# A change to a kernel

A Trainium2 kernel in Tile for eight cores. Each change is traced through the code before it is run; then its result is given, and at the end why.

## The inputs

From the reference program:

~~~python
D_MODEL = 1024
BATCH = 1
SEQ = 512
DEPTH = 2
GRID_W = 64
CTX_LEN = 256
HEAD_DIM = 64
N_HEADS = D_MODEL // HEAD_DIM
A_HEADS = 3 * N_HEADS // 8
A_KV = 2
B_HEADS = N_HEADS // 4
C_HEADS = N_HEADS - A_HEADS - B_HEADS
C_KV = 2
MIX_WIDTH = N_HEADS * HEAD_DIM
WINDOW = 128
A_BLOCK = 128
NA_KH = 8
NA_KW = 16
NA_QCOLS = 16
NA_SLAB = NA_QCOLS + NA_KW
C_BLOCK = 128
FFN_HIDDEN = ((8 * D_MODEL + 3 * 256 - 1) // (3 * 256)) * 256
ROPE_THETA = 10000.0
EPS = 1e-6
NEG_INF = -1e30
_IN_WIDTHS = (A_HEADS * HEAD_DIM, A_KV * HEAD_DIM, A_KV * HEAD_DIM,
              B_HEADS * HEAD_DIM, B_HEADS * HEAD_DIM, B_HEADS * HEAD_DIM,
              C_HEADS * HEAD_DIM, C_KV * HEAD_DIM, C_KV * HEAD_DIM)
IN_WIDTH = sum(_IN_WIDTHS)
IN_SPLIT_POINTS = tuple(int(v) for v in np.cumsum(_IN_WIDTHS)[:-1])
kernel_name = 'hymba_style_diffusion_hybrid_block'
_drawn_inputs = setup_float32
def setup_float32(seed: int = 0) -> dict:
    key = jax.random.key(0)
    ks = jax.random.split(key, 17)
    f32 = jnp.float32
    def nrm(k, shape, s):
        return jax.random.normal(k, shape, f32) * s
    return {
        'x': nrm(ks[0], (BATCH, SEQ, D_MODEL), 1.0),
        'c': nrm(ks[1], (BATCH, D_MODEL), 1.0),
        'ctx': nrm(ks[2], (BATCH, CTX_LEN, D_MODEL), 1.0),
        'c_ctx': nrm(ks[3], (D_MODEL,), 1.0),
        'w_mod': nrm(ks[4], (DEPTH, D_MODEL, 6 * D_MODEL), 0.5 * D_MODEL ** -0.5),
        'b_mod': nrm(ks[5], (DEPTH, 6 * D_MODEL), 0.01),
        'norm_attn': 1.0 + nrm(ks[6], (DEPTH, D_MODEL), 0.01),
        'norm_ffn': 1.0 + nrm(ks[7], (DEPTH, D_MODEL), 0.01),
        'w_in': nrm(ks[8], (DEPTH, D_MODEL, IN_WIDTH), D_MODEL ** -0.5),
        'qk_norm': 1.0 + nrm(ks[9], (DEPTH, 6, HEAD_DIM), 0.01),
        'sink': nrm(ks[10], (DEPTH, A_HEADS), 0.5),
        'rpb': nrm(ks[11], (DEPTH, B_HEADS, 2 * NA_KH - 1, 2 * NA_KW - 1), 0.1),
        'w_out': nrm(ks[12], (DEPTH, MIX_WIDTH, D_MODEL), MIX_WIDTH ** -0.5),
        'w_gate': nrm(ks[13], (DEPTH, D_MODEL, FFN_HIDDEN), D_MODEL ** -0.5),
        'w_up': nrm(ks[14], (DEPTH, D_MODEL, FFN_HIDDEN), D_MODEL ** -0.5),
        'w_down': nrm(ks[15], (DEPTH, FFN_HIDDEN, D_MODEL), FFN_HIDDEN ** -0.5),
    }
def setup_float32(seed=0):
    import zlib
    import numpy as np
    out = dict(_drawn_inputs(seed))
    spreads = {}
    factors = {'b_mod': 4.519, 'norm_attn': 8.0, 'norm_ffn': 8.0, 'qk_norm': 8.0, 'sink': 8.0, 'rpb': 8.0}
    for name, (base, spread) in spreads.items():
        noise = np.random.default_rng([zlib.crc32(name.encode()), seed]).standard_normal(out[name].shape)
        drawn = base * np.exp(spread * noise) if base else spread * noise
        out[name] = __import__('jax').numpy.asarray(drawn.astype(out[name].dtype))
    for name, factor in factors.items():
        out[name] = (out[name] * factor).astype(out[name].dtype)
    return out
def setup_inputs():
    return {k: jnp.asarray(v).astype(jnp.bfloat16) for k, v in setup_float32(0).items()}
~~~

## The kernel

This version passes the check below.

~~~python
import numpy as np
import ml_dtypes
import concourse.bass as bass
from concourse import mybir
AF = mybir.ActivationFunctionType
OP = mybir.AluOpType
AX = mybir.AxisListType.X
bf = mybir.dt.bfloat16
f16 = mybir.dt.float16
f32 = mybir.dt.float32
f32r = mybir.dt.float32r
ALL = ("core_a", "core_b", "hbm")
GROUPS = [list(range(8))]
NEG = -1e30
EPS = 1e-6
HT = (128, 128, 96)
def input_shard_spec():
    return {
        "w_gate": (None, None, ALL),
        "w_up": (None, None, ALL),
        "w_down": (None, ALL, None),
    }
def _tables():
    p = np.arange(128)
    d = p % 64
    q = (p // 64) * 64 + 63 - d
    cb = np.zeros((128, 384), np.float32)
    cb[:, 0:128] = np.eye(128)
    cb[:, 128:256] = 1.0
    cb[p, 256 + q] = 1.0
    cf = np.zeros((128, 256), np.float32)
    for m in range(128):
        if m % 64 < 32:
            cf[m + 32, m] = -1.0
        else:
            cf[m - 32, m] = 1.0
    cf[:, 128:256] = (p[:, None] // 64) == (p[None, :] // 64)
    t = np.arange(512)
    inv = 10000.0 ** (-np.arange(16, dtype=np.float32) / 16)
    ang = np.concatenate([(t // 64)[:, None] * inv, (t % 64)[:, None] * inv], -1).astype(np.float32)
    cs = np.zeros((3, 128, 1024), np.float32)
    cs[0, :, :512] = np.cos(ang)[:, d % 32].T
    cs[0, :, 512:] = np.sin(ang)[:, d % 32].T
    cs[1, :, :512] = 1.0
    cs[2] = cs[0]
    c = np.arange(896)
    bb = np.zeros((3, 128, 896), np.float32)
    bb[0] = np.where(np.abs(c[None] - 384 - q[:, None]) <= 128, 0, NEG)
    ws = np.clip(q % 64 - 8, 0, 48)[:, None]
    kc = (c % 64)[None]
    bb[1] = np.where((kc >= ws) & (kc < ws + 16), 0, NEG)
    pc = np.zeros((8, 128, 16), np.float32)
    for r in range(8):
        ty = 0 if r < 3 else (1 if r < 5 else 2)
        for l in range(2):
            pc[r, l * 6 + 2 * ty, l * 2] = 0.125
            pc[r, l * 6 + 2 * ty + 1, l * 2 + 1] = 1.0
            for h in range(2):
                if ty == 0:
                    pc[r, l * 6 + 2 * r + h, 4 + l * 2 + h] = 1.0
                else:
                    pc[r, :, 8 + l * 2 + h] = NEG
        pc[r, :, 12] = 1.0 if ty == 1 else 0.0
    b16 = ml_dtypes.bfloat16
    return cb.astype(b16), np.eye(128).astype(np.float16), cf, cs, bb.astype(b16), pc
def kernel(tc, ins, outs):
    nc = tc.nc
    V, A, T, G = nc.vector, nc.scalar, nc.tensor, nc.gpsimd
    cb_n, i16_n, cf_n, cs_n, bb_n, pc_n = _tables()
    cb_d = nc.inline_tensor(cb_n, "tcb")
    i16_d = nc.inline_tensor(i16_n, "ti16")
    cf_d = nc.inline_tensor(cf_n, "tcf")
    cs_d = nc.inline_tensor(cs_n, "tcs")
    bb_d = nc.inline_tensor(bb_n, "tbb")
    pc_d = nc.inline_tensor(pc_n, "tpc")
    pid = nc.sync.partition_id()
    memo = {}
    def table(vals):
        v = vals[0]
        for i in range(1, 8):
            if vals[i] != vals[i - 1]:
                if i not in memo:
                    memo[i] = pid >= i
                v = memo[i] * (vals[i] - vals[i - 1]) + v
        return v
    Q0 = [0, 128, 256, 640, 768, 1408, 1536, 1664]
    K0 = [384, 384, 448, 896, 1024, 1792, 1792, 1856]
    K1 = [384, 448, 448, 960, 1088, 1792, 1856, 1856]
    V0 = [512, 512, 576, 1152, 1280, 1920, 1920, 1984]
    V1 = [512, 576, 576, 1216, 1344, 1920, 1984, 1984]
    TYPE = [0, 0, 0, 1, 1, 2, 2, 2]
    from contextlib import ExitStack
    with ExitStack() as st:
        st.enter_context(nc.allow_non_contiguous_dma(reason="small tables"))
        P = st.enter_context(tc.sbuf_pool(name="pers", bufs=1))
        W = st.enter_context(tc.sbuf_pool(name="work", bufs=1))
        W2 = st.enter_context(tc.sbuf_pool(name="work2", bufs=2))
        W3 = st.enter_context(tc.sbuf_pool(name="work3", bufs=3))
        W4 = st.enter_context(tc.sbuf_pool(name="work4", bufs=4))
        DR = st.enter_context(tc.tile_pool(name="dram", bufs=1, space=bass.MemoryType.DRAM))
        PS = st.enter_context(tc.psum_pool(name="ps1", bufs=8))
        sync = nc.sync.dma_start
        def bank(dt=f32, n=512):
            return PS.tile([128, n], dt, name="bank", tag="bank")
        def pt(shape, dt, name, tag=None):
            return P.tile(shape, dt, name=name, tag=tag or name)
        st.enter_context(tc.manual_schedule(engines={
            mybir.EngineType.PE, mybir.EngineType.DVE, mybir.EngineType.Activation, mybir.EngineType.SP}))
        A.preload_act_table_set("natural_log_exp_and_others")
        def krows(ap):
            return ap.rearrange("(k p) c -> p k c", p=128)
        crow = pt([16, 128], bf, "crow")
        sync(out=crow[0:8, :], in_=ins["c"][0, :].rearrange("(k p) -> k p", p=128))
        nc.scalar.dma_start(out=crow[8:16, :], in_=ins["c_ctx"][:].rearrange("(k p) -> k p", p=128))
        brow = pt([96, 128], bf, "brow")
        nc.scalar.dma_start(out=brow[:], in_=ins["b_mod"][:, :].rearrange("l (j p) -> (l j) p", p=128))
        grow = pt([32, 128], bf, "grow")
        nc.scalar.dma_start(out=grow[0:16, :], in_=ins["norm_attn"][:, :].rearrange("l (j p) -> (l j) p", p=128))
        nc.scalar.dma_start(out=grow[16:32, :], in_=ins["norm_ffn"][:, :].rearrange("l (j p) -> (l j) p", p=128))
        cb = pt([128, 384], bf, "cb")
        sync(out=cb[:], in_=cb_d[:, :])
        i16 = pt([128, 128], f16, "i16")
        sync(out=i16[:], in_=i16_d[:, :])
        xa = [pt([128, 2, 1024], bf, f"xa{s}", f"x{s}") for s in range(3)]
        wm0 = pt([128, 8, 256], bf, "wm0", "wm0")
        def xsrc(s):
            src = ins["ctx"][0] if s == 2 else ins["x"][0, 256 * s:256 * s + 256]
            return src.rearrange("(t p) d -> p t d", p=128)
        sync(out=xa[2][:], in_=xsrc(2))
        sync(out=wm0[:], in_=krows(ins["w_mod"][0])[:, :, bass.ds(pid * 256, 256)])
        sync(out=xa[0][:], in_=xsrc(0))
        def load_win(l):
            w = pt([128, 8, 384], bf, f"win{l}")
            src = krows(ins["w_in"][l])
            for h in range(2):
                queue(w[:, 4 * h:4 * h + 4, 0:128], src[:, 4 * h:4 * h + 4, bass.ds(table(Q0), 128)])
            for i, tb in enumerate((K0, K1, V0, V1)):
                queue(w[:, :, 128 + 64 * i:192 + 64 * i], src[:, :, bass.ds(table(tb), 64)])
            return w
        pending = []
        def queue(dst, src):
            pending.append((dst, src))
        def feed(gate, n=1):
            for i in range(min(n, len(pending))):
                dst, src = pending.pop(0)
                if i == 0:
                    e = dst
                    while len(e.shape) > 2:
                        e = e[:, 0]
                    V.tensor_copy(e[0:1, 0:1], gate)
                sync(out=dst, in_=src)
        win = [load_win(0)]
        for dst, src in pending[0:2]:
            sync(out=dst, in_=src)
        del pending[0:2]
        pc = pt([128, 16], f32, "pc")
        sync(out=pc[:], in_=pc_d[bass.ds(pid, 1)].rearrange("o p f -> (o p) f"))
        qkrow = pt([12, 64], bf, "qkrow")
        sync(out=qkrow[:], in_=ins["qk_norm"][:, :, :].rearrange("l j d -> (l j) d"))
        sinkc = pt([12, 1], bf, "sinkc")
        sync(out=sinkc[:], in_=ins["sink"][:, :].rearrange("l h -> (l h)").unsqueeze(1))
        rrow = pt([60, 31], bf, "rrow")
        for l in range(2):
            sync(out=rrow[30 * l:30 * l + 30, :],
                 in_=ins["rpb"][l, bass.ds(table([0, 0, 0, 0, 2, 2, 2, 2]), 2)].rearrange("h r j -> (h r) j"))
        queue(xa[1][:], xsrc(1))
        cf = pt([128, 256], f32, "cf")
        queue(cf[:], cf_d[:, :])
        zd = DR.tile([60, 128], bf, name="zd")
        braw = []
        def load_bias(l):
            w = pt([128, 29, 64], bf, f"braw{l}", ("braw", "wm0")[l])
            for up in range(2):
                base = zd[:]
                src = bass.AP(base.tensor, base.offset + (30 * l + 1 - up) * 128,
                              [[1, 64], [128, 29], [1, 64]])
                queue(w[64 * up:64 * up + 64], src)
            braw.append(w)
        cs = pt([128, 1024], f32, "cs")
        queue(cs[:], cs_d[bass.ds(table(TYPE), 1)].rearrange("o p f -> (o p) f"))
        load_bias(0)
        bb = pt([128, 896], bf, "bb")
        queue(bb[:], bb_d[bass.ds(table(TYPE), 1)].rearrange("o p f -> (o p) f"))
        wm1 = pt([128, 8, 512], bf, "wm1", "wm")
        for h in range(2):
            queue(wm1[:, 4 * h:4 * h + 4], krows(ins["w_mod"][0])[:, 4 * h:4 * h + 4, bass.ds(pid * 512 + 2048, 512)])
        xrow = [pt([32, 1024], bf, f"xrow{s}", ("x3", "xr1", "xr2")[s]) for s in range(3)]
        for s, src in ((2, ins["ctx"][0, bass.ds(pid * 32, 32)]), (0, ins["x"][0, bass.ds(pid * 32, 32)]),
                       (1, ins["x"][0, bass.ds(pid * 32 + 256, 32)])):
            queue(xrow[s][:], src)
        def load_out(l):
            w = pt([128, 8, 1024], bf, f"wout{l}", "wout")
            for h in range(8):
                queue(w[:, h, :], ins["w_out"][l, 128 * h:128 * h + 128])
            return w
        def load_ffn(l):
            g = pt([128, 8, 352], bf, f"wg{l}")
            u = pt([128, 8, 352], bf, f"wu{l}")
            for w, n in ((g, "w_gate"), (u, "w_up")):
                for h in range(2):
                    queue(w[:, 4 * h:4 * h + 4], krows(ins[n][l])[:, 4 * h:4 * h + 4])
            d = pt([128, 3, 1024], bf, f"wd{l}")
            for h in range(2):
                queue(d[:, h, :], ins["w_down"][l, 128 * h:128 * h + 128])
            queue(d[0:96, 2, :], ins["w_down"][l, 256:352])
            return g, u, d
        wout = [load_out(0)]
        wffn = [load_ffn(0)]
        I = cb[:, 0:128]
        ONES = cb[:, 128:256]
        J = cb[:, 256:384]
        epsc = pt([128, 1], f32, "epsc")
        V.memset(epsc[:], EPS)
        sg = pt([16, 128], f32, "sg")
        cc_ = pt([16, 128], f32, "cclamp")
        V.tensor_scalar(cc_[:], crow[:], -40.0, None, OP.max)
        A.activation(sg[:], cc_[:], AF.Exp, scale=-1.0)
        A.activation(sg[:], sg[:], AF.Ln, bias=1.0)
        A.activation(sg[:], sg[:], AF.Exp, scale=-1.0)
        sc = pt([16, 128], f32, "sc")
        V.tensor_tensor(sc[:], cc_[:], sg[:], OP.mult)
        sch = pt([16, 128], bf, "sch")
        V.tensor_copy(sch[:], sc[:])
        scl = pt([16, 128], bf, "scl")
        V.tensor_tensor(scl[:], sc[:], sch[:], OP.subtract)
        b = bank()
        T.matmul(b[:, 0:16], lhsT=sch[:], rhs=I[0:16, 0:16], start=True, stop=True)
        T.matmul(b[:, 16:32], lhsT=scl[:], rhs=I[0:16, 0:16], start=True, stop=True)
        sc4 = pt([128, 8, 4], bf, "sc4")
        V.tensor_copy(sc4[:].rearrange("p k (c s) -> p c s k", c=2),
                      b[:, 0:32].rearrange("p (c s k) -> p c s k", c=2, s=2))
        def gather(dst, src, ns, stream):
            with tc.collective(replica_groups=GROUPS, shared_outs=[dst], sems=1, stream=stream) as cc:
                inc = cc.remote_dma_broadcast_einops(dst, src, remote_sem=cc.sems[0], repeat="R p f -> S p R f")
                cc.wait_inc(cc.sems[0], inc, acquire=[dst], expected_ns=ns)
        def a2a(dst, src, pat, ns, stream):
            with tc.collective(replica_groups=GROUPS, shared_outs=[dst], sems=1, stream=stream) as cc:
                inc = cc.remote_dma_broadcast_einops(dst, src, remote_sem=cc.sems[0], rearrange=pat)
                cc.wait_inc(cc.sems[0], inc, acquire=[dst], expected_ns=ns)
        vecs = pt([128, 128], f32, "vecs")
        def modulation(w, nj, tag, l, v0, nfeed=0):
            b = bank()
            for j in range(nj):
                for k in range(8):
                    T.matmul(b[:, 4 * j:4 * j + 4], lhsT=w[:, k, j * 128:(j + 1) * 128], rhs=sc4[:, k, :],
                             start=(k == 0), stop=(k == 7))
            m4 = pt([128, nj, 4], f32, f"m4{tag}")
            V.tensor_copy(m4[:], b[:, 0:4 * nj].rearrange("p (j s) -> p j s", j=nj))
            mine = pt([128, nj, 2], f32, f"mmine{tag}")
            V.tensor_tensor(mine[:], m4[:, :, 0:2], m4[:, :, 2:4], OP.add)
            feed(mine[0:1, 0, 0:1], nfeed)
            allm = pt([128, 8, 2 * nj], f32, f"mall{tag}")
            gather(allm[:], mine[:].rearrange("p j s -> p (j s)"), 1000, "m")
            yield
            mv = pt([128, 2, nj, 8], f32, f"mv{tag}")
            bv = vecs[:, 48 * l + 8 * v0:48 * l + 8 * v0 + 8 * nj].unsqueeze(1).broadcast_to([128, 2, 8 * nj])
            V.tensor_tensor(mv[:].rearrange("p s v d -> p s (v d)"),
                            allm[:].rearrange("p r (j s) -> p s (r j)", s=2), bv, OP.add)
            for v, off in ((1, 96), (4, 112)):
                if v0 <= v < v0 + nj:
                    gv = vecs[:, off + 8 * l:off + 8 * l + 8].unsqueeze(1).broadcast_to([128, 2, 8])
                    V.scalar_tensor_tensor(mv[:, :, v - v0, :], mv[:, :, v - v0, :], 1.0, gv, OP.add, OP.mult)
            for v in range(nj):
                M[l, v0 + v] = mv[:, :, v, :]
            yield
        M = {}
        def mvec(l, s, v):
            return M[l, v][:, s // 2, :]
        def bc(ap, n=32):
            return ap.unsqueeze(2).broadcast_to([128, 8, n])
        def warm(n):
            b = bank()
            for _ in range(n):
                T.matmul(b[:, 0:384], lhsT=ONES, rhs=cb[:, 0:384], start=True, stop=True)
        mod_a = modulation(wm0, 2, "a", 0, 0, 5)
        ss = pt([128, 6], f32, "ss")
        rf = pt([128, 6], f32, "rf")
        xh = [pt([128, 2, 1024], f16, f"xh{s}", ("wg1", "wu1", "wd1")[s]) for s in range(3)]
        h0 = [None] * 3
        def square(s):
            for t in range(2):
                jk = W.tile([128, 1024], bf, name=f"junk{t}", tag=("yo", "junk")[t])
                i = 2 * s + t
                if t:
                    A.activation(jk[:], xa[s][:, t, :], AF.Square, accum_out=ss[:, i:i + 1])
                else:
                    V.tensor_tensor_reduce(jk[:], xa[s][:, t, :], xa[s][:, t, :], 1.0, 0.0, OP.mult, OP.add,
                                           accum_out=ss[:, i:i + 1])
        def rstd(s):
            c2 = slice(2 * s, 2 * s + 2)
            A.activation(rf[:, c2], ss[:, c2], AF.Ln, scale=1.0 / 1024, bias=epsc[:, 0:1])
            A.activation(rf[:, c2], rf[:, c2], AF.Exp, scale=-0.5)
        def scale(s):
            for t in range(2):
                i = 2 * s + t
                V.tensor_scalar(xh[s][:, t, :], xa[s][:, t, :], rf[:, i:i + 1], None, OP.mult)
        hb = {}
        def flip(s):
            hb[s] = []
            for d4 in range(2):
                b = bank(f16, 1024)
                for dd in range(4):
                    for t in range(2):
                        o = 256 * dd + 128 * t
                        T.transpose(b[:, o:o + 128], xh[s][:, t, 512 * d4 + 128 * dd:512 * d4 + 128 * dd + 128], i16[:])
                hb[s].append(b)
        def first_h(s):
            h0[s] = W4.tile([128, 8, 256], f16, name=f"h0{s}", tag="hg")
            for d4 in range(2):
                b = hb[s][d4]
                for dd in range(4):
                    k = 4 * d4 + dd
                    gn, sh = mvec(0, s, 1)[:, k:k + 1], mvec(0, s, 0)[:, k:k + 1]
                    if d4:
                        A.activation(h0[s][:, k, :], b[:, 256 * dd:256 * dd + 256], AF.Identity, scale=gn, bias=sh)
                    else:
                        V.tensor_scalar(h0[s][:, k, :], b[:, 256 * dd:256 * dd + 256], gn, sh, OP.mult, OP.add)
        square(2)
        rstd(2)
        scale(2)
        next(mod_a)
        b = bank()
        T.matmul(b[:, 0:96], lhsT=brow[:], rhs=I[0:96, 0:96], start=True, stop=True)
        T.matmul(b[:, 96:128], lhsT=grow[:], rhs=I[0:32, 0:32], start=True, stop=True)
        flip(2)
        square(0)
        V.tensor_copy(vecs[:], b[:, 0:128])
        warm(3)
        rstd(0)
        scale(0)
        selb = pt([12, 8], bf, "selb")
        G.tensor_copy(selb[:], pc[0:12, 0:8])
        qk2 = pt([12, 2, 64], bf, "qk2")
        G.tensor_copy(qk2[:], qkrow[:].unsqueeze(1).broadcast_to([12, 2, 64]))
        sk2 = pt([12, 128], bf, "sk2")
        G.tensor_copy(sk2[:], sinkc[:].broadcast_to([12, 128]))
        gq = pt([128, 4], f32, "gq")
        sink = pt([128, 4], f32, "sinkt")
        nsink = pt([128, 4], f32, "nsink")
        def small_vectors():
            b = bank()
            T.matmul(b[:, 0:4], lhsT=qk2[:].rearrange("p a b -> p (a b)"), rhs=selb[:, 0:4], start=True, stop=True)
            T.matmul(b[:, 4:8], lhsT=sk2[:], rhs=selb[:, 4:8], start=True, stop=True)
            V.tensor_copy(gq[:], b[:, 0:4])
            V.tensor_tensor(sink[:], b[:, 4:8], pc[:, 8:12], OP.add)
            V.tensor_scalar(nsink[:], sink[:], -1.0, None, OP.mult)
        Qz = [[pt([128, 256], f32r, f"Qz{s}{j}") for j in range(2)] for s in range(3)]
        for s in range(3):
            G.memset(Qz[s][0][64:128, :].bitcast(f32), 0.0)
            G.memset(Qz[s][1][0:64, :].bitcast(f32), 0.0)
        Kh = [pt([128, 768], f32r, f"Kh{j}") for j in range(2)]
        KROW = (64, 0)
        for j in range(2):
            G.memset(Kh[j][64 - 64 * j:128 - 64 * j, :].bitcast(f32), 0.0)
            G.memset(Kh[j][KROW[j]:KROW[j] + 1, :].bitcast(f32), 1.0)
        Vt = pt([128, 6, 2, 65], f16, "Vt")
        G.memset(Vt[:, :, :, 64:65], 1.0)
        zt = pt([60, 128], bf, "zt")
        G.memset(zt[:], 0.0)
        G.tensor_scalar(zt[:, 48:79], rrow[:], pc[0:60, 12:13], None, OP.mult)
        sync(out=zd[:], in_=zt[:])
        bias = []
        def make_bias(l):
            bt = pt([128, 2, 896], bf, f"bias{l}")
            for h in range(2):
                (V if l else G).tensor_tensor(bt[:, h, :], braw[l][:, 15 * h:15 * h + 14, :].rearrange("p r c -> p (r c)"), bb[:], OP.add)
            bias.append(bt)
        Rm = pt([128, 128], f32r, "Rm")
        BLK = pt([128, 128], f32r, "BLK")
        xT = [pt([128, 8, 32], f32, f"xT{s}") for s in range(3)]
        def load_residual():
            for s in (2, 0, 1):
                b = bank(bf, 1024)
                for k in range(8):
                    T.transpose(b[:, 32 * k:32 * k + 32], xrow[s][:, 128 * k:128 * k + 128], I[0:32, 0:32])
                A.copy(xT[s][:].rearrange("p a b -> p (a b)"), b[:, 0:256])
        H = [None] * 3
        def norm_gather(l, s, vg):
            gain, shift = mvec(l, s, vg + 1), mvec(l, s, vg)
            sq = W2.tile([128, 8, 32], bf, name="sq")
            A.activation(sq[:], xT[s][:], AF.Square)
            gx = W2.tile([128, 8, 32], f32, name="gx")
            V.tensor_tensor(gx[:], xT[s][:], bc(gain), OP.mult)
            yield
            b = bank()
            for k in range(8):
                T.matmul(b[:, 0:32], lhsT=ONES, rhs=sq[:, k, :], start=(k == 0), stop=(k == 7))
            rs = W2.tile([128, 32], f32, name="rs")
            A.activation(rs[:], b[:, 0:32], AF.Ln, scale=1.0 / 1024, bias=epsc[:, 0:1])
            A.activation(rs[:], rs[:], AF.Exp, scale=-0.5)
            yield
            V.tensor_tensor(gx[:], gx[:], rs[:].unsqueeze(1).broadcast_to([128, 8, 32]), OP.mult)
            h = W2.tile([128, 8, 32], f16, name="h")
            V.tensor_tensor(h[:], gx[:], bc(shift), OP.add)
            hg = W4.tile([128, 8, 8, 32], f16, name="hg", tag="hg")
            gather(hg[:].rearrange("p r k t -> p r (k t)"), h[:].rearrange("p k t -> p (k t)"), 3000, f"s{s}")
            H[s] = hg
        def rhs_of(hg, k):
            return hg[:, k, :] if len(hg.shape) == 3 else hg[:, :, k, :]
        def proj(l, o, hg, c0):
            for k in range(8):
                T.matmul(o, lhsT=win[l][:, k, c0:c0 + 128], rhs=rhs_of(hg, k), start=(k == 0), stop=(k == 7))
        def qkv(l, s, hg, only_kv=False):
            a0 = 256 if only_kv else 0
            sl = slice(a0, 512)
            b = bank()
            if not only_kv:
                proj(l, b[:, 0:256], hg, 0)
            proj(l, b[:, 256:512], hg, 128)
            sq = W2.tile([128, 512], f32r, name="qsq")
            tg = W2.tile([128, 512], f32r, name="tg")
            def square_heads():
                A.activation(sq[:, sl], b[:, sl], AF.Square)
            def gain_heads():
                for w in range(1 if only_kv else 0, 2):
                    o, i, g = tg[:, 256 * w:256 * w + 256], b[:, 256 * w:256 * w + 256], gq[:, 2 * l + w:2 * l + w + 1]
                    if l == 0 and s != 1:
                        V.tensor_scalar(o, i, g, None, OP.mult)
                    else:
                        A.activation(o, i, AF.Identity, scale=g)
            if l == 0 and s == 2:
                gain_heads()
                square_heads()
            else:
                square_heads()
                gain_heads()
            yield
            bv = bank()
            proj(l, bv[:, 0:256], hg, 256)
            vf = W2.tile([128, 256], f16, name="vf")
            A.copy(vf[:], bv[:, 0:256])
            yield
            b2 = bank()
            T.matmul(b2[:, sl], lhsT=BLK[:], rhs=sq[:, sl], start=True, stop=True)
            rs = W2.tile([128, 512], f32, name="qrs")
            A.activation(rs[:, sl], b2[:, sl], AF.Ln, scale=1.0 / 64, bias=epsc[:, 0:1])
            A.activation(rs[:, sl], rs[:, sl], AF.Exp, scale=-0.5)
            y = tg[:].bitcast(f32)
            if s < 2:
                b3 = bank()
                T.matmul(b3[:, sl], lhsT=Rm[:], rhs=tg[:, sl], start=True, stop=True)
                nw = 1 if only_kv else 2
                def r3(ap):
                    return ap.rearrange("p (w t) -> p w t", w=nw)
                def tb(c):
                    return cs[:, c + 256 * s:c + 256 * s + 256].unsqueeze(1).broadcast_to([128, nw, 256])
                t1 = W2.tile([128, 512], f32, name="rt1")
                V.tensor_tensor(r3(t1[:, sl]), r3(y[:, sl]), tb(0), OP.mult)
                t2 = W.tile([128, 512], f32, name="rt2")
                V.tensor_tensor(r3(t2[:, sl]), r3(b3[:, sl]), tb(512), OP.mult)
                V.tensor_tensor(t1[:, sl], t1[:, sl], t2[:, sl], OP.add)
                y = t1[:]
            yield
            bt = bank(f16, 1024)
            for t in range(2):
                T.transpose(bt[:, 128 * t:128 * t + 128], vf[:, 128 * t:128 * t + 128], i16[:])
            V.tensor_copy(Vt[:, 2 * s:2 * s + 2, :, 0:64], bt[:, 0:256].rearrange("p (t h d) -> p t h d", t=2, h=2))
            for j in range(2):
                p = slice(64 * j, 64 * j + 64)
                V.tensor_tensor(Kh[j][p, 256 * s:256 * s + 256], y[p, 256:512], rs[p, 256:512], OP.mult)
            if only_kv:
                return
            yield
            for j in range(2):
                p = slice(64 * j, 64 * j + 64)
                V.tensor_tensor(Qz[s][j][p, :], y[p, 0:256], rs[p, 0:256], OP.mult)
        FEEDS = ({(1, 0): 4, (1, 1): 3}, {(0, 0): 1, (0, 1): 2, (1, 0): 2, (1, 1): 2})
        KEYS = ((0, 1, 2, 3, 4, 5), (0, 1, 2, 3, 4, 5), (4, 5))
        def clear_rows():
            for s in range(2):
                for j in range(2):
                    V.memset(Qz[s][j][KROW[j]:KROW[j] + 1, :].bitcast(f32), 0.0)
        PTs, pss, oAs = {}, {}, [None] * 3
        def head(l, s, j):
            keys = KEYS[s]
            nk = len(keys)
            sk = 2 * l + j
            nm = W4.tile([128, 2, 2], f32, name="nm")
            ng = W4.tile([128, 2], bf, name="ng")
            qs = [Qz[s][j][:, 128 * t:128 * t + 128] for t in range(2)]
            def scores(o, t, ks):
                T.matmul(o, lhsT=qs[t], rhs=Kh[j][:, 256 * ks:256 * ks + 256], start=True, stop=(ks == 2))
                if ks < 2:
                    c = 384 - 256 * s - 128 * t + 256 * ks
                    T.matmul(o, lhsT=J, rhs=bias[l][:, j, c:c + 256], start=False, stop=True)
            if s < 2:
                for t in range(2):
                    b = bank()
                    scores(b[:, 0:256], t, 0)
                    scores(b[:, 256:512], t, 2)
                    V.tensor_reduce(nm[:, 0, t:t + 1], b[:], AX, OP.max, negate=True)
                yield
            b = bank()
            for t in range(2):
                scores(b[:, 256 * t:256 * t + 256], t, 1 if s < 2 else 2)
            V.tensor_reduce(nm[:, 1, :], b[:].rearrange("p (t k) -> p t k", t=2), AX, OP.max, negate=True)
            if s < 2:
                V.scalar_tensor_tensor(ng[:], nm[:, 0, :], nsink[:, sk:sk + 1], nm[:, 1, :], OP.min, OP.min)
            else:
                V.tensor_scalar(ng[:], nm[:, 1, :], nsink[:, sk:sk + 1], None, OP.min)
            feed(nm[0:1, 1, 0:1], FEEDS[l].get((s, j), 0))
            yield
            rb = bank()
            kr = slice(KROW[j], KROW[j] + 1)
            for t in range(2):
                T.matmul(rb[kr, 128 * t:128 * t + 128], lhsT=ng[:, t:t + 1], rhs=I, start=True, stop=True)
            yield
            (A.copy if s == 2 or (s, j) == (0, 0) else V.tensor_copy)(Qz[s][j][kr, :], rb[kr, 0:256])
            yield
            PT = W3.tile([128, 6, 256], f16, name="PT")
            for k2 in range(nk // 2):
                b = bank()
                for kk in range(2):
                    k = keys[2 * k2 + kk]
                    o = b[:, 256 * kk:256 * kk + 256]
                    T.matmul(o, lhsT=Kh[j][:, 128 * k:128 * k + 128], rhs=Qz[s][j][:], start=True, stop=(k >= 4))
                    if k < 4:
                        for t in range(2):
                            c = 384 - 256 * s - 128 * t + 128 * k
                            T.matmul(o[:, 128 * t:128 * t + 128], lhsT=bias[l][:, j, c:c + 128], rhs=J,
                                     start=False, stop=(t == 1))
                A.activation(PT[:, 2 * k2:2 * k2 + 2, :].rearrange("p a b -> p (a b)"), b[:], AF.Exp)
            ps_ = W2.tile([128, 2], f32, name=f"psk{j}")
            A.activation(ps_[:], ng[:], AF.Exp, bias=sink[:, sk:sk + 1])
            pss[s, j] = ps_
            PTs[s, j] = PT
        def values(l, s):
            keys = KEYS[s]
            nk = len(keys)
            O = W2.tile([128, 2, 2, 64], f16, name="O")
            b = bank()
            for j in range(2):
                for t in range(2):
                    o = b[:, 65 * (2 * j + t):65 * (2 * j + t) + 65]
                    for ki, k in enumerate(keys):
                        T.matmul(o, lhsT=PTs[s, j][:, ki, 128 * t:128 * t + 128], rhs=Vt[:, k, j, :],
                                 start=(ki == 0), stop=(ki == nk - 1))
            ov = b[:, 0:260].rearrange("p (j t d) -> p j t d", j=2, d=65)
            rc = W2.tile([128, 2, 2], f32, name="rc")
            for j in range(2):
                V.tensor_tensor(rc[:, j, :], ov[:, j, :, 64], pss[s, j][:], OP.add)
            V.reciprocal(rc[:], rc[:])
            for j in range(2):
                V.tensor_tensor(O[:, :, j, :], ov[:, j, :, 0:64], rc[:, j, :].unsqueeze(2).broadcast_to([128, 2, 64]), OP.mult)
            yield
            b = bank(f16, 1024)
            for t in range(2):
                T.transpose(b[:, 128 * t:128 * t + 128], O[:, t].rearrange("p j d -> p (j d)"), i16[:])
            oT = W2.tile([128, 256], f16, name="oT")
            V.tensor_copy(oT[:], b[:, 0:256])
            oA = W2.tile([128, 8, 32], f16, name="oA")
            a2a(oA[:], oT[:], "R p (S f) -> S p R f", 2000, f"s{s}")
            oAs[s] = oA
        def out_proj(l, s):
            oA = oAs[s]
            b = bank()
            for k in range(8):
                for r in range(8):
                    T.matmul(b[:, 32 * k:32 * k + 32], lhsT=wout[l][:, r, k * 128:(k + 1) * 128], rhs=oA[:, r, :],
                             start=(r == 0), stop=(r == 7))
            yield
            add_residual(l, s, b, 2)
            yield from norm_gather(l, s, 3)
        def add_residual(l, s, b, v, dst=None):
            t = W2.tile([128, 8, 32], f32, name="go")
            V.tensor_tensor(t[:], b[:, 0:256].rearrange("p (k t) -> p k t", k=8), bc(mvec(l, s, v)), OP.mult)
            V.tensor_tensor((dst or xT[s])[:], xT[s][:], t[:], OP.add)
        turn = [0]
        RC = [None] * 3
        def ffn(l, s):
            hg = H[s]
            wg, wu, wd = wffn[l]
            act = W2.tile([128, 3, 256], bf, name="act")
            chain = []
            def activate():
                m, h, b, gc, e = chain.pop(0)
                gs = W.tile([128, 256], f32, name="gs")
                V.tensor_tensor(gs[0:h], gc[0:h], e[0:h], OP.mult)
                V.tensor_tensor(act[0:h, m, :], b[0:h, 0:256], gs[0:h], OP.mult)
            for m in range(3):
                h = HT[m]
                bg, bu = bank(), bank()
                def mm(b, w):
                    for k in range(8):
                        T.matmul(b[0:h, 0:256], lhsT=w[:, k, 128 * m:128 * m + h], rhs=rhs_of(hg, k),
                                 start=(k == 0), stop=(k == 7))
                mm(bg, wg)
                e = W2.tile([128, 256], f32, name="se")
                gc = W2.tile([128, 256], f32, name="gc")
                V.tensor_scalar(gc[0:h], bg[0:h, 0:256], -40.0, None, OP.max)
                A.activation(e[0:h], gc[0:h], AF.Exp, scale=-1.0)
                A.activation(e[0:h], e[0:h], AF.Ln, bias=1.0)
                A.activation(e[0:h], e[0:h], AF.Exp, scale=-1.0)
                yield
                mm(bu, wu)
                chain.append((m, h, bu, gc, e))
                if m:
                    activate()
                feed(gc[0:1, 0:1], 1 if s == 1 else 2)
                yield
            turn[0] += 1
            last = l == 1 and s == 1
            tags = [f"x{turn[0] % 2}", f"x{2 + turn[0] % 2}"]
            if last:
                part = [pt([128, 8, 4, 32], bf, f"partl{i}", ("x1", "xr1")[i]) for i in range(2)]
            else:
                part = [pt([128, 8, 8, 32], bf, f"part{turn[0]}", tags[0])]
            bs = [bank() for _ in range(4)]
            def down(k, m):
                h = HT[m]
                o = bs[k // 2][:, 256 * (k % 2):256 * (k % 2) + 256]
                T.matmul(o, lhsT=wd[0:h, m, k * 128:(k + 1) * 128], rhs=act[0:h, m, :],
                         start=(m == 0), stop=(m == 2))
            for k in range(0, 8, 2):
                down(k, 0)
                down(k, 1)
            activate()
            feed(act[0:1, 1, 0:1], 1 if s == 1 else 2)
            yield
            for k2 in range(4):
                down(2 * k2, 2)
                for m in range(3):
                    down(2 * k2 + 1, m)
                src = bs[k2][:].rearrange("p (k r t) -> p r k t", k=2, r=8)
                if last:
                    dst = part[k2 // 2][:, :, 2 * (k2 % 2):2 * (k2 % 2) + 2, :]
                else:
                    dst = part[0][:, :, 2 * k2:2 * k2 + 2, :]
                if k2 % 2:
                    A.copy(dst, src)
                else:
                    V.tensor_copy(dst, src)
                if last and k2 % 2:
                    i = k2 // 2
                    rec = pt([128, 8, 128], bf, f"recl{i}", ("x3", "xr2")[i])
                    a2a(rec[:], part[i][:].rearrange("p r k t -> p r (k t)"), "R p S f -> S p R f", 2000, f"s{i + 1}")
                    RC[s] = (RC[s] or []) + [rec] if i else [rec]
                if k2 == 1:
                    yield
            if not last:
                rec = pt([128, 8, 256], bf, f"rec{turn[0]}", tags[1])
                a2a(rec[:], part[0][:].rearrange("p r k t -> p r (k t)"), "R p S f -> S p R f", 3000, f"s{s}")
                RC[s] = rec
        def last_sum():
            s, b = 1, [bank() for _ in range(2)]
            yo = W.tile([32, 1024], bf, name="yo")
            ks = [slice(4 * i, 4 * i + 4) for i in range(2)]
            for i in range(2):
                for r in range(8):
                    T.matmul(b[i][:, 0:128], lhsT=I, rhs=RC[s][i][:, r, :], start=(r == 0), stop=(r == 7))
            bt = []
            for i in range(2):
                t = W2.tile([128, 4, 32], f32, name="got", tag="go")
                V.tensor_tensor(t[:], b[i][:, 0:128].rearrange("p (k t) -> p k t", k=4),
                                mvec(1, s, 5)[:, ks[i]].unsqueeze(2).broadcast_to([128, 4, 32]), OP.mult)
                xo = W2.tile([128, 4, 32], bf, name="xol", tag="sq")
                V.tensor_tensor(xo[:], xT[s][:, ks[i], :], t[:], OP.add)
                bt.append(bank(bf, 1024))
                for k in range(4):
                    T.transpose(bt[i][0:32, 128 * k:128 * k + 128], xo[:, k, :], I)
            for i in range(2):
                V.tensor_copy(yo[:, 512 * i:512 * i + 512], bt[i][0:32, 0:512])
                ya = pt([32, 8, 512], bf, f"yal{i}", ("wm", "wout")[i])
                gather(ya[:], yo[:, 512 * i:512 * i + 512], 2500, f"s{i + 1}")
                sync(out=outs[0][0, 256 * s:256 * s + 256, 512 * i:512 * i + 512].rearrange("(r p) f -> p r f", p=32),
                     in_=ya[:])
        def ffn_sum(l, s):
            rec = RC[s]
            b = bank()
            for r in range(8):
                T.matmul(b[:, 0:256], lhsT=I, rhs=rec[:, r, :], start=(r == 0), stop=(r == 7))
            yield
            if l == 0:
                add_residual(l, s, b, 5)
                yield from norm_gather(1, s, 0)
                return
            xo = W2.tile([128, 8, 32], bf, name="xo")
            add_residual(l, s, b, 5, xo)
            yield
            b = bank(bf, 1024)
            for k in range(8):
                T.transpose(b[0:32, 128 * k:128 * k + 128], xo[:, k, :], I)
            yo = W.tile([32, 1024], bf, name="yo")
            V.tensor_copy(yo[:], b[0:32, :])
            ya = pt([32, 8, 1024], bf, f"ya{s}", "wout")
            gather(ya[:], yo[:], 3500, "s0")
            sync(out=outs[0][0, 256 * s:256 * s + 256].rearrange("(r p) f -> p r f", p=32), in_=ya[:])
        live = {}
        def go(name, make=None, n=1):
            if name not in live:
                live[name] = make()
            for _ in range(n):
                if next(live[name], "end") == "end":
                    del live[name]
                    return
        def Hd(l, s, j, n=1):
            go(("h", s, j), lambda: head(l, s, j), n)
        def Va(l, s):
            go(("v", s), lambda: values(l, s))
        def Qk(l, s, n=1):
            go(("q", s), lambda: qkv(l, s, h0[s] if l == 0 else H[s], l == 1 and s == 2), n)
        def Op(l, s):
            go(("o", s), lambda: out_proj(l, s))
        def Ff(l, s, n=1):
            for _ in range(n):
                i = steps.get((l, s), 0)
                steps[l, s] = i + 1 + (i < 6 and i % 2 == 0)
                go(("f", s), lambda: ffn(l, s), steps[l, s] - i)
        steps = {}
        def Fh(l, s):
            steps[l, s] = steps.get((l, s), 0) + 1
            go(("f", s), lambda: ffn(l, s))
        def Su(l, s):
            go(("s", s), lambda: ffn_sum(l, s))
        flip(0)
        next(mod_a)
        first_h(2)
        first_h(0)
        small_vectors()
        feed(h0[2][0:1, 7, 0:1], 10)
        G.tensor_copy(BLK[:], cf[:, 128:256])
        G.tensor_copy(Rm[:], cf[:, 0:128])
        square(1)
        Qk(0, 2, 2)
        rstd(1)
        scale(1)
        Qk(0, 0)
        flip(1)
        first_h(1)
        feed(h0[0][0:1, 7, 0:1], 8)
        Qk(0, 0, 2)
        Qk(0, 2)
        Qk(0, 1, 2)
        Qk(0, 0)
        Qk(0, 2, 2)
        Hd(0, 2, 0)
        Hd(0, 2, 1)
        Qk(0, 1)
        Hd(0, 2, 0, 2)
        Hd(0, 2, 1, 2)
        mod_b = modulation(wm1, 4, "b", 0, 2)
        next(mod_b)
        wm2 = pt([128, 8, 768], bf, "wm2", "wm")
        for h in range(8):
            queue(wm2[:, h:h + 1], krows(ins["w_mod"][1])[:, h:h + 1, bass.ds(pid * 768, 768)])
        win.append(load_win(1))
        load_bias(1)
        make_bias(0)
        Hd(0, 2, 0)
        Hd(0, 2, 1)
        Qk(0, 1)
        Qk(0, 0)
        load_residual()
        Hd(0, 0, 0)
        def attend(l, mid=lambda i: None):
            Hd(l, 0, 0)
            Qk(l, 1)
            mid(0)
            Hd(l, 0, 1, 2)
            mid(1)
            Hd(l, 0, 0, 2)
            Hd(l, 1, 0)
            Hd(l, 0, 0)
            Hd(l, 0, 1, 2)
            Hd(l, 1, 0)
            Hd(l, 1, 1)
            Hd(l, 0, 1)
            Hd(l, 1, 0, 2)
            Hd(l, 1, 1)
            mid(2)
            Hd(l, 1, 0)
            Hd(l, 1, 1)
            mid(3)
            Hd(l, 1, 1)
            Va(l, 0)
            mid(4)
            Hd(l, 1, 1)
            Va(l, 0)
            mid(5)
            Va(l, 1)
            Op(l, 0)
            Va(l, 1)
            Op(l, 0)
        def mid0(i):
            if i < 2:
                Va(0, 2)
                return
            if i == 2:
                next(mod_b)
            Op(0, 2)
        attend(0, mid0)
        Op(0, 0)
        Op(0, 0)
        feed(oAs[0][0:1, 0, 0:1], 1)
        Ff(0, 2)
        Ff(0, 2)
        Op(0, 1)
        Op(0, 1)
        wout.append(load_out(1))
        Fh(0, 2)
        Op(0, 1)
        Fh(0, 2)
        Op(0, 1)
        Ff(0, 2, 3)
        wffn.append(load_ffn(1))
        Ff(0, 0)
        clear_rows()
        mod_c = modulation(wm2, 6, "c", 1, 0)
        next(mod_c)
        Ff(0, 0, 2)
        Su(0, 2)
        next(mod_c)
        Su(0, 2)
        Ff(0, 0)
        Su(0, 2)
        Fh(0, 1)
        Su(0, 2)
        Fh(0, 1)
        Ff(0, 0, 2)
        Ff(0, 1, 2)
        Su(0, 0)
        Ff(0, 1)
        Su(0, 0)
        Ff(0, 1)
        Su(0, 0)
        Su(0, 0)
        Ff(0, 1)
        make_bias(1)
        Qk(1, 2, 4)
        Su(0, 1)
        Su(0, 1)
        Su(0, 1)
        Qk(1, 0)
        Su(0, 1)
        Qk(1, 0, 4)
        feed(Qz[0][1][0:1, 0:1], 4)
        warm(4)
        Qk(1, 1, 2)
        Hd(1, 0, 0)
        Qk(1, 1, 2)
        attend(1)
        Op(1, 0)
        Op(1, 0)
        feed(oAs[0][0:1, 0, 0:1], 99)
        warm(10)
        Ff(1, 0)
        Op(1, 1)
        Op(1, 1)
        Fh(1, 0)
        Op(1, 1)
        Fh(1, 0)
        Ff(1, 0)
        Op(1, 1)
        Ff(1, 0, 3)
        Ff(1, 1)
        Fh(1, 1)
        Su(1, 0)
        Su(1, 0)
        Fh(1, 1)
        Su(1, 0)
        Ff(1, 1, 4)
        warm(4)
        last_sum()
        assert not live, live
~~~

## The check

Each version is built for the chip and then run in the instruction-level simulator with its race detector on. The run must end, and the outputs must be finite and agree with the reference within bounds. A version can fail by a data race, a semaphore race, a deadlock, NaN or inf, wrong values, a read of memory that it has not written, or a refusal by the build. The simulator fills memory that was never written with NaN and refuses most reads of bytes that still belong to an earlier tile. Tile gives a tile its slot at its first write; tiles of one tag take their slots in the order in which the code first writes them, while other ready work may be reordered; a deadlock over slots is found when the kernel is built.

## Change 1, to the kernel above

~~~diff
--- before.py
+++ after.py
@@ -418,6 +418,7 @@
                         V.tensor_scalar(o, i, g, None, OP.mult)
                     else:
                         A.activation(o, i, AF.Identity, scale=g)
+            yield
             if l == 0 and s == 2:
                 gain_heads()
                 square_heads()
@@ -721,23 +722,19 @@
         G.tensor_copy(BLK[:], cf[:, 128:256])
         G.tensor_copy(Rm[:], cf[:, 0:128])
         square(1)
-        Qk(0, 2, 2)
+        Qk(0, 2, 3)
         rstd(1)
         scale(1)
-        Qk(0, 0)
+        Qk(0, 0, 2)
         flip(1)
         first_h(1)
         feed(h0[0][0:1, 7, 0:1], 8)
         Qk(0, 0, 2)
         Qk(0, 2)
-        Qk(0, 1, 2)
+        Qk(0, 1, 3)
         Qk(0, 0)
-        Qk(0, 2, 2)
-        Hd(0, 2, 0)
-        Hd(0, 2, 1)
+        Qk(0, 2)
         Qk(0, 1)
-        Hd(0, 2, 0, 2)
-        Hd(0, 2, 1, 2)
         mod_b = modulation(wm1, 4, "b", 0, 2)
         next(mod_b)
         wm2 = pt([128, 8, 768], bf, "wm2", "wm")
@@ -746,51 +743,63 @@
         win.append(load_win(1))
         load_bias(1)
         make_bias(0)
-        Hd(0, 2, 0)
-        Hd(0, 2, 1)
         Qk(0, 1)
+        warm(6)
         Qk(0, 0)
-        load_residual()
         Hd(0, 0, 0)
+        Qk(0, 2)
         def attend(l, mid=lambda i: None):
             Hd(l, 0, 0)
+            mid(0)
+            Hd(l, 0, 0, 2)
             Qk(l, 1)
-            mid(0)
-            Hd(l, 0, 1, 2)
+            Hd(l, 0, 1)
+            Hd(l, 0, 0)
+            Hd(l, 0, 1)
             mid(1)
-            Hd(l, 0, 0, 2)
             Hd(l, 1, 0)
-            Hd(l, 0, 0)
             Hd(l, 0, 1, 2)
             Hd(l, 1, 0)
             Hd(l, 1, 1)
             Hd(l, 0, 1)
+            mid(2)
             Hd(l, 1, 0, 2)
             Hd(l, 1, 1)
-            mid(2)
+            mid(3)
             Hd(l, 1, 0)
             Hd(l, 1, 1)
-            mid(3)
-            Hd(l, 1, 1)
-            Va(l, 0)
             mid(4)
             Hd(l, 1, 1)
             Va(l, 0)
             mid(5)
+            Hd(l, 1, 1)
+            Va(l, 0)
+            mid(6)
             Va(l, 1)
             Op(l, 0)
+            Op(l, 0)
             Va(l, 1)
-            Op(l, 0)
         def mid0(i):
-            if i < 2:
+            if i == 0:
+                Hd(0, 2, 0)
+                Hd(0, 2, 1)
+            elif i == 1:
+                Hd(0, 2, 0, 2)
+                Hd(0, 2, 1, 2)
+                Hd(0, 2, 0)
+                Hd(0, 2, 1)
+                load_residual()
                 Va(0, 2)
-                return
-            if i == 2:
-                next(mod_b)
-            Op(0, 2)
+            elif i == 2:
+                Va(0, 2)
+            else:
+                if i == 3:
+                    next(mod_b)
+                Op(0, 2)
         attend(0, mid0)
         Op(0, 0)
         Op(0, 0)
+        warm(4)
         feed(oAs[0][0:1, 0, 0:1], 1)
         Ff(0, 2)
         Ff(0, 2)
@@ -826,23 +835,26 @@
         Su(0, 0)
         Ff(0, 1)
         make_bias(1)
-        Qk(1, 2, 4)
-        Su(0, 1)
+        Qk(1, 2, 5)
+        warm(6)
         Su(0, 1)
         Su(0, 1)
         Qk(1, 0)
         Su(0, 1)
-        Qk(1, 0, 4)
+        Qk(1, 0, 2)
+        Su(0, 1)
+        Qk(1, 0, 3)
         feed(Qz[0][1][0:1, 0:1], 4)
         warm(4)
-        Qk(1, 1, 2)
+        Qk(1, 1, 3)
         Hd(1, 0, 0)
         Qk(1, 1, 2)
+        warm(8)
         attend(1)
         Op(1, 0)
         Op(1, 0)
         feed(oAs[0][0:1, 0, 0:1], 99)
-        warm(10)
+        warm(18)
         Ff(1, 0)
         Op(1, 1)
         Op(1, 1)
~~~

### Trace

1. The diff, hunk by hunk.
- `qkv` gains a `yield` after the projection and before `square_heads`/`gain_heads`; each call has one more piece, and bank `b` now lives across a yield.
- First layer-0 block: `Qk` counts change, four `Hd(0, 2, …)` lines leave. Tags touched include `qsq`, `tg`, `vf`, `qrs`, `rt1`, `bank`.
- Second block: more `Hd(0, 2, …)` leave, `warm(6)` enters, `load_residual` moves, a last `Qk(0, 2)` follows `Hd(0, 0, 0)`.
- `attend` and `mid0` are reordered, with a new index 6; `PT`, `psk`, `ng`, `oA` are touched.
- `warm(4)`, `warm(6)`, `warm(8)`, `warm(18)`: one bank each.
- Layer 1: `Qk(1, 2, 5)`, `Qk(1, 0, 2)`, `Qk(1, 0, 3)`, `Qk(1, 1, 3)`, and `Su(0, 1)` moves.

2. Pieces of the new `qkv`: p1 projection into `b`; p2 `sq` and `tg`; p3 `bv` and `vf`; p4 `b2` and `rs` (name `qrs`), plus `t1` when s < 2; p5 `Vt` and `Kh`; p6 `Qz`. With `only_kv` the generator returns in p5. Are all pieces reached?
- Layer 0, s=2: 3+1+1+1 = 6.
- s=0: 2+2+1+1 = 6.
- s=1: 3+1+1, then one in `attend` = 6.
- Layer 1: s=2 takes 5 and ends; s=0 takes 1+2+3 = 6; s=1 takes 3+2+1 = 6.
No generator is left in `live` by this hunk.

3. Head counts. For s < 2 a head has five pieces, for s=2 four.
- (0,0): one before `attend`, then 1+2+1 = 5.
- (0,1): 1+1+2+1 = 5.
- (1,0): 1+1+2+1 = 5.
- (1,1): five single calls.
- (2,j): one in `mid(0)`, then 2+1 in `mid(1)` = 4.
`Va(0, 2)` runs in `mid(1)` and `mid(2)`; `Op(0, 2)` runs for i = 3, 4, 5, 6, four pieces. `Op(l, 0)` has two in `attend` and two after. `Su(0, 1)` still has four calls. Counts agree.

4. Do reads still follow their writers? `Hd(0, 0, 0)` p1 uses `Kh` columns 0:256 and 512:768, written by p5 of s=0 and s=2 earlier; its p2 uses 256:512, written by p5 of s=1 earlier. `Hd(0, 2, 0)` reads `Qz[2]` after p6 of s=2. `load_residual` fills `xT[2]` before `add_residual` in the second `Op(0, 2)`, and `next(mod_b)` at i=3 sets `M[0, 2]` before it. Each of these is closed.

5. Banks. Across yields `b` of `qkv` lives p1 to p2, `rb` lives p3 to p4, and an `out_proj` bank lives p1 to p2. At `Qk(0, 0, 2)` before `flip(1)`, p1 and p2 are in one call, so nothing is held when `flip(1)` takes two. The eight slots are far from used up.

6. The two-slot tags in layer 0. The new emission order is: s2 p1-p3; s0 p1-p2; s0 p3-p4; s2 p4; s1 p1-p3; s0 p5; s2 p5; s1 p4; (`mod_b`, `make_bias`); s1 p5; `warm(6)`; s0 p6; `Hd(0, 0, 0)`; s2 p6.
- `qsq`: s2 and s0 are both read in their p4 before s1's p2. Two at most.
- `tg`: s0 is last read in its p4, so s1 takes that slot although s2's `tg` is read until p6 (`y = tg[:].bitcast(f32)`). Two.
- `rt1`: only s0 and s1 use it. Two.

7. `vf`: s2 and s0 are written, and s1's p3 writes a third before either p5 transposes. Is that a cycle? The waiting writer is ACT (`A.copy(vf[:], bv[:, 0:256])`). The releasing reader is PE, `T.transpose(bt[:, …], vf[:, …], i16[:])` in s0 p5. On PE only the s1 projections stand before it, and none waits for that ACT copy. ACT stalls, PE proceeds, the slot is freed. The original order has the same three with the same escape, so a third tile is no deadlock by itself; only a cycle is.

8. `qrs`: `rs = W2.tile([128, 512], f32, name="qrs")`, two slots. It is written by ACT in p4 (`A.activation(rs[:, sl], b2[:, sl], AF.Ln, …)`) and read by DVE in p5 (`Kh`) and again in p6 (`Qz[s][j][p, :], y[p, 0:256], rs[p, 0:256]`).
- s0 p4 takes slot 1, s2 p4 takes slot 2.
- s1 p4 wants a third. At that point s0 and s2 have had only p5; both p6 reads are still to come.
So s1's `Ln` on ACT must wait for DVE's `Qz` multiply in s0 p6 or s2 p6.

9. Can DVE reach one of these? `st.enter_context(tc.manual_schedule(engines={…DVE…}))` names DVE, ACT, PE and SP, which keeps those engines to the written order. In that order s1 p5 comes first: `V.tensor_tensor(Kh[j][p, 256 * s:256 * s + 256], y[p, 256:512], rs[p, 256:512], OP.mult)` reads s1's `rs`. It needs the `Ln` and `Exp` on ACT, which need the slot. The `Qz` multiplies of s0 stand behind it on DVE, those of s2 further back. The cycle is: ACT `Ln` (s1) → slot → DVE `Qz` (s0) → DVE order → DVE `Kh` (s1) → ACT `rs` (s1).

10. Did the old order avoid it? There `Qk(0, 2, 2)` issued both the `Kh` and the `Qz` pieces of s2 before `Qk(0, 1)` wrote its `rs`, so s2's slot was released by DVE work that precedes s1's `Kh`. Changing that call to `Qk(0, 2)` and moving the `Qz` piece behind `Hd(0, 0, 0)` removes the release. Unlike with `vf`, the releasing reader here stands behind the blocked consumer on the same engine.

11. Remaining places, briefly. Layer 1: s2's `rs` ends in p5 within one call, s0 finishes p6 before s1 starts, so two slots suffice. `PT` has three slots: the s=2 pair is written in `mid(1)` and read by `Va(0, 2)` p1 in the same call, before (0,0) p5; then (0,0), (0,1) and (1,0) take three, and (1,1) p5 follows `Va(l, 0)` p1, whose matmuls free two. `nm` and `ng` have four slots: (0,0), (2,0) and (2,1) precede (0,1). No further fault is found.

12. Forecast. Operands are unchanged and the counts are right, so neither an operand refusal nor wrong values should come first. The `qrs` cycle does not depend on timing, since both engine orders are fixed by the code. It should be met when slots are assigned, as a deadlock found by the build. The remaining doubt is whether DVE might be allowed to pull the `Qz` multiplies forward, which `manual_schedule` speaks against.

Verdict before the run: it deadlocks (chance of passing: 6 in 100).

### Result

The version deadlocked.

~~~text
concourse.bass_interp.DeadlockException: Deadlock detected!
Tile oA_1143 (needed by I-1145, InstRemoteDMABroadcastHostgenTriggerAnt from kernel.py::237) is waiting for a slot of tag 'oA' (without tag= or offset=, a tile's tag is its name) of pool 'work2' (bufs=2); all of that tag's slots are held by oA_1020, oA_825.
Tile qrs_533 (needed by I-534, InstActivation from kernel.py::437) is waiting for a slot of tag 'qrs' (without tag= or offset=, a tile's tag is its name) of pool 'work2' (bufs=2); all of that tag's slots are held by qrs_471, qrs_483.
If the tiles on a line above must be live at the same time, raise bufs= for their tag or give some of them another tag.
Core 0, ins I-535, InstActivation from kernel.py::438 deadlocked waiting for instruction I-534, InstActivation from kernel.py::437 to complete in instruction I-535
Core 0, ins I-595, InstTensorTensor from kernel.py::461 deadlocked waiting for instruction I-535, InstActivation from kernel.py::438 to complete in instruction I-595
Core 0, ins I-596, InstTensorTensor from kernel.py::461 deadlocked waiting for instruction I-535, InstActivation from kernel.py::438 to complete in instruction I-596
Core 0, ins I-596, InstTensorTensor from kernel.py::461 deadlocked waiting for instruction I-595, InstTensorTensor from kernel.py::461 to start in instruction I-596
Core 0, ins I-604, InstTensorTensor from kernel.py::467 deadlocked waiting for instruction I-596, InstTensorTensor from kernel.py::461 to start in instruction I-604
Core 0, ins I-605, InstTensorTensor from kernel.py::467 deadlocked waiting for instruction I-604, InstTensorTensor from kernel.py::467 to start in instruction I-605
Core 0, ins I-609, InstMatmult from kernel.py::483 deadlocked waiting for instruction I-604, InstTensorTensor from kernel.py::467 to complete in instruction I-609
Core 0, ins I-610, InstMatmult from kernel.py::486 deadlocked waiting for instruction I-609, InstMatmult from kernel.py::483 to start in instruction I-610
[cut]
~~~

## Trying a fix

Steps 8 to 10 found it: qrs_533, wanted by I-534, waits on qrs_471 and qrs_483; I-595/I-596 are s1's `Kh` multiplies ahead of I-604/I-605, s0's `Qz`. One `Qz` release must precede s1's fourth piece; the s2 piece used to, at no cost in space. oA_1143 only follows.

~~~diff
--- before.py
+++ after.py
@@ -735,4 +735,5 @@
         Qk(0, 0)
         Qk(0, 2)
+        Qk(0, 2)
         Qk(0, 1)
         mod_b = modulation(wm1, 4, "b", 0, 2)
@@ -748,5 +749,4 @@
         Qk(0, 0)
         Hd(0, 0, 0)
-        Qk(0, 2)
         def attend(l, mid=lambda i: None):
             Hd(l, 0, 0)
~~~

The s2 `Qz` multiplies now stand on DVE before s1's `Ln` needs its slot and before s1's `Kh`, so one `qrs` slot is freed without waiting on s1. The s2 calls still total six, and no tile grows. `PT` reaches exactly three before `Va(0, 2)` and `ng` at most four, each released by earlier work. What remains is a fault that the deadlock hid, such as one among the moved `Op` pieces and collectives; the recount shows none. Chance of passing: 88 in 100.

The patched version passed the check.

The run confirms that s2's `Qz` release cures the cycle for the check, and that the `oA` wait goes without a mend of its own; nothing was run on a chip. "must precede s1's fourth piece" is too strict: with two slots, DVE order needs it only before s1's fifth piece, and a third slot would also break this cycle, if SBUF has room for it. The patch gives up only the late `Qz` piece of s2, not the other moves.

## Why change 1 failed

`W2` has `bufs=2`, and a slot is freed only after its tile's last use, here a read. A third writer may wait for that reader, unless the reader itself depends on the waiting write. Here both `Qz` multiplies that could free a `qrs` slot stand on DVE behind s=1's `Kh` multiply, a consumer of the waiting tile. The original kernel was protected by its later `Qk(0, 2, 2)`, which issued s=2's `Kh` and `Qz` multiplies before s=1's `Ln`.

On a chip. The build stops while the instructions are being ordered, so no program exists and nothing reaches a chip.

The trace in hindsight. The forecast was right, by the right cause. Steps 8 and 9 decided it. The message settles step 12's doubt: DVE did not pull `Qz` forward.

Step 11 is false in "before (0,0) p5". The new `attend` issues (0,0) p5 before `mid(1)`, so `PT` holds (0,0), (2,0), (2,1). That is three of three slots, so its conclusion stands.

Step 5's "`rb` lives p3 to p4" fails for s=2 heads, where it is p2 to p3. Its list of banks held across a yield also leaves out `bu` and `bs` in `ffn` and `b` in `ffn_sum`; no bank is reported waiting.

The piece counts of steps 2 and 3 recount correctly. Step 6's two-slot `tg` claim agrees with no `tg` being reported waiting. The reported `oA` wait was not traced; the patched version leaves `oA` alone and passes, so that wait was a consequence.

To carry over. When a change to the order of generator pieces delays a tile's last reader, count for each tag the tiles that are written before that reader and not yet read for the last time. If the count exceeds `bufs`, check whether every reader that could free a slot depends on the waiting write, for instance by standing behind a consumer of the waiting tile on the same in-order engine, or through a chain over several engines.
